# A change to a kernel

A Trainium2 kernel in raw Bass. Each change is traced through the code before it is run; then its result is given, and at the end why.

## The inputs

From the reference program:

~~~python
D_MODEL = 1024
BATCH = 1
SEQ = 512
DEPTH = 2
GRID_W = 64
CTX_LEN = 256
MLA_HEADS = 8
MLA_NOPE = 64
MLA_ROPE = 32
MLA_QK = MLA_NOPE + MLA_ROPE
MLA_V = 64
MLA_Q_RANK = 768
MLA_KV_RANK = 256
MLA_WIDTH = MLA_HEADS * MLA_V
MLA_SCALE = 1.0 / math.sqrt(MLA_QK)
NA_HEADS = 4
NA_HEAD_DIM = 64
NA_WIDTH = NA_HEADS * NA_HEAD_DIM
NA_WIN_R = 8
NA_WIN_C = 16
NA_SCALE = 1.0 / math.sqrt(NA_HEAD_DIM)
POOL_WINDOWS = (2, 4, 8, 16)
POOL_GROUPS = 4
POOL_GROUP_DIM = 64
POOL_WIDTH = POOL_GROUPS * POOL_GROUP_DIM
MIX_WIDTH = MLA_WIDTH + NA_WIDTH + POOL_WIDTH
IN_COLS = MLA_Q_RANK + MLA_KV_RANK + MLA_ROPE + 3 * NA_WIDTH + POOL_WIDTH
D_FF = 2816
N_MOD = 9
ROPE_BASE = 10000.0
Q_BLOCK = 128
EPS = 1e-6
kernel_name = "hybrid_mla_natten_pool_macaron_dit"
_drawn_inputs = setup_inputs
def setup_inputs(seed: int = 0) -> dict:
    key = jax.random.key(seed)
    ks = jax.random.split(key, 24)
    f32 = jnp.float32
    L = DEPTH
    def nrm(k, shape, s):
        return jax.random.normal(k, shape, f32) * s
    return {
        "x": nrm(ks[0], (BATCH, SEQ, D_MODEL), 1.0),
        "c": nrm(ks[1], (BATCH, D_MODEL), 1.0),
        "ctx": nrm(ks[2], (BATCH, CTX_LEN, D_MODEL), 1.0),
        "c_ctx": nrm(ks[3], (D_MODEL,), 1.0),
        "w_mod": nrm(ks[4], (L, D_MODEL, N_MOD * D_MODEL), 0.5 * D_MODEL ** -0.5),
        "b_mod": nrm(ks[5], (L, N_MOD * D_MODEL), 0.02),
        "w_ffn_gate": nrm(ks[6], (L, 2, D_MODEL, D_FF), D_MODEL ** -0.5),
        "w_ffn_up": nrm(ks[7], (L, 2, D_MODEL, D_FF), D_MODEL ** -0.5),
        "w_ffn_down": nrm(ks[8], (L, 2, D_FF, D_MODEL), D_FF ** -0.5),
        "w_in": nrm(ks[9], (L, D_MODEL, IN_COLS), D_MODEL ** -0.5),
        "g_cq": 1.0 + nrm(ks[10], (L, MLA_Q_RANK), 0.05),
        "w_q_up": nrm(ks[11], (L, MLA_Q_RANK, MLA_HEADS * MLA_QK), MLA_Q_RANK ** -0.5),
        "g_ckv": 1.0 + nrm(ks[12], (L, MLA_KV_RANK), 0.05),
        "w_kv_up": nrm(ks[13], (L, MLA_KV_RANK, MLA_HEADS * (MLA_NOPE + MLA_V)), MLA_KV_RANK ** -0.5),
        "g_mla_q": 1.0 + nrm(ks[14], (L, MLA_QK), 0.05),
        "g_mla_k": 1.0 + nrm(ks[15], (L, MLA_QK), 0.05),
        "g_na_q": 1.0 + nrm(ks[16], (L, NA_HEAD_DIM), 0.05),
        "g_na_k": 1.0 + nrm(ks[17], (L, NA_HEAD_DIM), 0.05),
        "na_rpb": nrm(ks[18], (L, NA_HEADS, 2 * NA_WIN_R - 1, 2 * NA_WIN_C - 1), 0.1),
        "w_pool": nrm(ks[19], (L, POOL_GROUPS, POOL_GROUP_DIM, POOL_GROUP_DIM), POOL_GROUP_DIM ** -0.5),
        "pool_scale": 1.0 + nrm(ks[20], (L, POOL_WIDTH), 0.05),
        "w_out": nrm(ks[21], (L, MIX_WIDTH, D_MODEL), MIX_WIDTH ** -0.5),
    }
def setup_inputs(seed=0):
    import zlib
    import numpy as np
    out = dict(_drawn_inputs(seed))
    spreads = {}
    factors = {'ctx': 3.042,
     'g_cq': 8.0,
     'g_ckv': 8.0,
     'g_mla_q': 8.0,
     'g_mla_k': 8.0,
     'g_na_q': 8.0,
     'g_na_k': 8.0,
     'na_rpb': 25.055,
     'pool_scale': 5.949}
    for name, (base, spread) in spreads.items():
        noise = np.random.default_rng([zlib.crc32(name.encode()), seed]).standard_normal(out[name].shape)
        drawn = base * np.exp(spread * noise) if base else spread * noise
        out[name] = __import__('jax').numpy.asarray(drawn.astype(out[name].dtype))
    for name, factor in factors.items():
        out[name] = (out[name] * factor).astype(out[name].dtype)
    return out
~~~

## The kernel

This version passes the check below. Parts that the changes do not touch are left out, as marked.

~~~python
from contextlib import ExitStack
import numpy as np
import concourse.bass as bass
from concourse import mybir
F32 = mybir.dt.float32
F32R = mybir.dt.float32r
ALU = mybir.AluOpType
ACT = mybir.ActivationFunctionType
AX_X = mybir.AxisListType.X
P = 128
D_MODEL = 1024
KD = D_MODEL // P
SEQ, CTX = 512, 256
TOK = SEQ + CTX
PARTS = ((0, SEQ), (SEQ, TOK))
DEPTH = 2
GRID_W = 64
MLA_HEADS, NOPE, ROPE, V_DIM = 8, 64, 32, 64
# ... lines 19 to 21 left out
NA_HEADS, NA_DIM, WIN_R, WIN_C = 4, 64, 8, 16
NA_WIDTH = NA_HEADS * NA_DIM
# ... lines 24 to 35 left out
BIAS_SLOTS = RPB_R - 1
STATS = 6
V_BMOD, V_GCQ, V_GCKV, V_PSC, V_GQ, V_GK, V_GNQ, V_GNK, V_C = 0, 72, 78, 80, 82, 83, 84, 85, 86
# ... lines 39 to 104 left out
MOD_GROUP = 4
# ... lines 106 to 114 left out
def program(nc, x, c, ctx_in, c_ctx, w_mod, b_mod, w_gate, w_up, w_down, w_in, g_cq, w_q_up, g_ckv, w_kv_up,
            g_mla_q, g_mla_k, g_na_q, g_na_k, na_rpb, w_pool, pool_scale, w_out,
            k_ident, k_perm, k_cos, k_sin, k_invcnt, out, na_bias):
    with ExitStack() as ctx:
        def sem(name):
            return ctx.enter_context(nc.semaphore(name))
        base = (nc.sbuf_base + 63) // 64 * 64
        place = {}
        def sb(name, shape, dt, at=None, off=0):
            nonlocal base
            size = int(np.prod(shape[1:])) * 4
            if at is None:
                start, base = base, base + (size + 31) // 32 * 32
            else:
                start = place[at][0] + off
                assert off + size <= place[at][1] + 0, (name, off, size, place[at])
            place[name] = (start, size)
            return nc.alloc_sbuf_tensor_at(name, shape, dt, offset=start)
# ... lines 133 to 143 left out
        sb("sarea", [P, 2 * HALF * TOK], F32)
        s_hi = sb("s_hi", [P, HALF, TOK], F32R, "sarea", 0)
        s_lo = sb("s_lo", [P, HALF, TOK], F32R, "sarea", HALF * TOK * 4)
# ... lines 147 to 151 left out
        q_f = sb("q_f", [P, MLA_HEADS, TOK], F32, "harea", 0)
        k_f = sb("k_f", [P, MLA_HEADS, TOK], F32, "harea", KD * TOK * 4)
        RQ, RK = Q_RANK // P, KV_RANK // P
        cq_hi = sb("cq_hi", [P, RQ, TOK], F32R, "sarea", 0)
        cq_f = sb("cq_f", [P, RQ, TOK], F32, "sarea", RQ * TOK * 4)
        cq_lo = sb("cq_lo", [P, RQ, TOK], F32R, "sarea", RQ * TOK * 4)
        ck_at = 2 * RQ * TOK * 4
        ck_hi = sb("ck_hi", [P, RK, TOK], F32R, "sarea", ck_at)
        ck_f = sb("ck_f", [P, RK, TOK], F32, "sarea", ck_at + RK * TOK * 4)
        ck_lo = sb("ck_lo", [P, RK, TOK], F32R, "sarea", ck_at + RK * TOK * 4)
# ... lines 162 to 172 stand in the diff
        ps = [sb(f"ps{i}", [P, POOLW], F32, "sarea", na_at + (i + 1) * POOLW * 4) for i in range(2)]
        inv_cnt = sb("inv_cnt", [P, POOLW], F32, "sarea", na_at + 3 * POOLW * 4)
        pool_hi = sb("pool_hi", [P, TOK], F32R, "sarea", na_at + 4 * POOLW * 4)
        sb("pbuf", [P, 2 * TOK], F32)
        pt_hi, pt_lo = (sb(n, [P, TOK // P, 4, P], F32R, "wring", 4 * i * TOK * 4) for i, n in enumerate(("pt_hi", "pt_lo")))
        prob = sb("prob", [P, 3, TOK], F32, "wring", 8 * TOK * 4)
        att_set = [[sb(n, [P, TOK], F32R, at, off * TOK * 4) for n, at, off in places]
                   for places in ((("qs_hi0", "sarea", 8), ("qs_lo0", "sarea", 9), ("ks_hi0", "sarea", 10),
                                   ("ks_lo0", "sarea", 11)),
                                  (("qs_hi1", "sarea", 12), ("qs_lo1", "sarea", 13), ("ks_hi1", "pbuf", 0),
# ... lines 183 to 202 left out
        mod_first = sb("mod_first", [P, KD, START_MOD * P], F32, "sarea", 0)
        vrows = sb("vrows", [P, DEPTH, P], F32, "sarea", START_MOD * KD * P * 4)
        vecs = sb("vecs", [P, DEPTH, P], F32)
# ... lines 206 to 209 left out
        pair = [ctx.enter_context(nc.psum_tensor(f"pair{i}", [P, 1024], F32)) for i in range(2)]
        pmid = ctx.enter_context(nc.psum_tensor("pmid", [P, 1024], F32))
        psum2 = ctx.enter_context(nc.psum_tensor("psum2", [P, 1024], F32))
        mod_ps = [pmid[:, 0:2], pmid[:, 512:514]]
        x_loaded, const_loaded = sem("x_loaded"), sem("const_loaded")
        vec_zero, vec_loaded = sem("vec_zero"), sem("vec_loaded")
        gain_scaled = sem("gain_scaled")
        const_set, cs_ready, vec_half_ready = sem("const_set"), sem("cs_ready"), sem("vec_half_ready")
        w_loaded = [sem("w_loaded0"), sem("w_loaded1")]
        w_hi_done, w_lo_done = sem("w_hi_done"), sem("w_lo_done")
        acc_done = sem("acc_done")
        acc_free = [sem("acc_free0"), sem("acc_free1")]
        mod_loaded, mod_step, mod_summed, mod_pair_read = (
            sem(f"mod_{k}") for k in ("loaded", "step", "summed", "pair_read"))
        mod_first_loaded = [sem(f"mod_first_loaded{i}") for i in range(START_MOD // MOD_GROUP)]
        mod_done = sem("mod_done")
        mod_free = [sem("mod_free0"), sem("mod_free1")]
        mv_ready = sem("mv_ready")
        gate_ready = sem("gate_ready")
        n_sq, n_acc, n_sum, n_std, n_rstd = (sem(f"n_{k}") for k in ("sq", "acc", "sum", "std", "rstd"))
        n_bc, n_t, n_hi, n_lo = (sem(f"n_{k}") for k in ("bc", "t", "hi", "lo"))
        s_hi_done = sem("s_hi_done")
        bias_neg, bias_filled, bias_stored = sem("bias_neg"), sem("bias_filled"), sem("bias_stored")
        table_loaded, blk_set, perm_ready = sem("table_loaded"), sem("blk_set"), sem("perm_ready")
        inv_loaded = sem("inv_loaded")
        pads_set, pool_step, pool_hi_done, pool_lo_done = (
            sem(n) for n in ("pads_set", "pool_step", "pool_hi_done", "pool_lo_done"))
        kr_spread, h_sq = sem("kr_spread"), sem("h_sq")
# ... lines 238 to 245 stand in the diff
        s_lo_done = sem("s_lo_done")
        out_staged, out_stored = sem("out_staged"), [sem("out_stored0"), sem("out_stored1")]
        def load(eng, t, src, dst):
            if not (t.stride == 0 and t.const < 2):
                eng.wait_ge(w_lo_done, t.n(-1))
            eng.dma_start(dst, src).then_inc(w_loaded[t.odd], 16)
        def split_hi(eng, t, w, done, raw=w_raw):
            if w == 0:
                return
# ... lines 255 to 257 left out
            eng.activation(w_hi[:, t.odd, 0:w], raw[:, t.odd, 0:w], ACT.Copy).then_inc(w_hi_done, 1)
        def split_lo(eng, t, w, raw=w_raw):
# ... lines 260 to 262 left out
            eng.tensor_tensor(w_lo[:, t.odd, 0:w], raw[:, t.odd, 0:w], w_hi[:, t.odd, 0:w].bitcast(F32),
                              ALU.subtract).then_inc(w_lo_done, 1)
        def read_out(o):
            return o.half(1)
        def product(eng, t, o, chunks, lhs, rhs, cols):
            products(eng, [(t, o, lhs)], chunks, rhs, cols)
        def products(eng, outs, chunks, rhs, cols, before_chunk=None):
            for t, o, _ in outs:
                if t is not None:
                    eng.wait_ge(w_lo_done, t.n(1))
                eng.wait_ge(acc_free[o.odd], o.half())
# ... lines 274 to 307 left out
        def norm_add(eng, q, k):
# ... lines 309 to 311 left out
            eng.tensor_tensor(acc[:, 0:w], acc[:, 0:w], sq[:, k.odd, 0:w], ALU.add).then_inc(n_acc, 1)
# ... lines 313 to 339 left out
        def norm_scale(eng, q, k):
# ... lines 341 to 346 left out
            cols = [(p, a, b) for p, (a, b) in enumerate(PARTS) if a < n["w"]] if n["shift"] else [(0, 0, n["w"])]
            for p, a, b in cols:
                last = eng.scalar_tensor_tensor(sq[:, k % 2, a:b], n["src"](k)[:, a:b], n["scale"](k, p),
                                                n["psum"][:, a:b], ALU.mult, ALU.mult)
# ... lines 351 to 395 left out
        for l in range(DEPTH):
            for b in range(3):
# ... lines 398 to 403 left out
                if b == 1:
                    gain = lambda col: lambda k, p, l=l: vecs[:, l, col + k:col + k + 1]
# ... lines 406 to 417 left out
        def mod_vectors(eng, l, b):
            mod_ready(eng, l * MOD_TILES + (3 * b + 2) * KD)
            for which, group, add in ((0, 3 * b + 1, 1.0), (1, 3 * b, 0.0)):
                u = l * MOD_TILES + group * KD
                for j in range(2):
                    eng.scalar_tensor_tensor(mv[:, which, :, j], mod[:, u:u + KD, j], add,
                                             vecs[:, l, V_BMOD + group * KD:V_BMOD + (group + 1) * KD],
                                             ALU.add, ALU.add).then_inc(mv_ready, 1)
        def gate_vectors(eng, l, b):
            mod_ready(eng, l * MOD_TILES + (3 * b + 3) * KD)
            group, u = 3 * b + 2, l * MOD_TILES + (3 * b + 2) * KD
            bias = vecs if b == 1 else vecs_half
            for j in range(2):
                eng.scalar_tensor_tensor(mv[:, 2, :, j], mod[:, u:u + KD, j], 1.0 if b == 1 else 0.5,
                                         bias[:, l, V_BMOD + group * KD:V_BMOD + (group + 1) * KD],
                                         ALU.mult, ALU.add).then_inc(gate_ready, 1)
# ... lines 434 to 451 left out
        def mod_accumulate(eng, v, part):
# ... lines 453 to 456 left out
            for k in range(part * KD // 2, (part + 1) * KD // 2):
                for j in range(2):
# ... lines 459 to 461 left out
                    else:
                        eng.wait_ge(mod_step, v.n(-PAIR_0) * PAIR_STEPS + (2 * k + j - 1))
                        eng.scalar_tensor_tensor(mod_acc[:, j, :], mod_raw[:, k, :], cs[:, k, j:j + 1],
                                                 mod_acc[:, j, :], ALU.mult, ALU.add).then_inc(mod_step, 1)
# ... lines 466 to 481 left out
        def ff_pe(eng, inst):
            cols = ff_cols(inst)
# ... lines 484 to 554 left out
        def ff_act(eng, inst):
            w = ff_cols(inst)[-1][1]
            eng.preload_act_table_set("silu_and_others")
            for half in range(2):
                n0, o0 = FF_T0[inst] + 30 * half, FF_O0[inst] + 30 * half
                s0 = (2 * inst + half) * HALF
                for a, b, _, _ in FF_SEGS[inst][half]:
                    for i in steps(eng, a, b):
                        t, o, s = Nth(i, 2, n0), Nth(i, 2, o0), Nth(i, 1, s0)
                        eng.wait_ge(acc_done, o.n(1))
                        eng.activation(sg[:, 0:w], pair[o.odd][:, 0:w], ACT.Silu).then_inc(acc_free[o.odd], 1)
                        split_hi(eng, t + 2, width(n0 + 2, 2, a, b), o)
                        eng.wait_ge(acc_free[(o + 1).odd], read_out(o + 1))
                        eng.activation(s_hi[:, bass.ds(i, 1), 0:w].rearrange("p a t -> p (a t)"), sf[:, 0:w],
                                       ACT.Copy).then_inc(s_hi_done, 1)
# ... lines 570 to 573 left out
                for a, b in ((0, 3), (3, 4)):
                    for i in steps(eng, a, b):
                        for j in range(2):
# ... lines 577 to 581 left out
                            if squares:
                                eng.wait_ge(acc_free[o.odd], read_out(o))
# ... lines 584 to 586 left out
        def residual(eng, o, d, cols):
# ... lines 588 to 593 left out
            last.then_inc(acc_free[o.odd], 1)
        def ff_dve(eng, inst):
            cols = ff_cols(inst)
            w = cols[-1][1]
            l, fi = divmod(inst, 2)
            for half in range(2):
                n0, o0 = FF_T0[inst] + 30 * half, FF_O0[inst] + 30 * half
                s0 = (2 * inst + half) * HALF
                for a, b, _, v0 in FF_SEGS[inst][half]:
                    for i in steps(eng, a, b):
# ... lines 604 to 610 left out
                        eng.wait_ge(acc_free[o.odd], read_out(o))
                        eng.tensor_tensor(sf[:, 0:w], pair[(o + 1).odd][:, 0:w], sg[:, 0:w],
                                          ALU.mult).then_inc(acc_free[(o + 1).odd], 1)
                        eng.wait_ge(s_hi_done, s.n(1))
                        eng.tensor_tensor(s_lo[:, bass.ds(i, 1), 0:w].rearrange("p a t -> p (a t)"), sf[:, 0:w],
                                          s_hi[:, bass.ds(i, 1), 0:w].bitcast(F32).rearrange("p a t -> p (a t)"),
                                          ALU.subtract).then_inc(s_lo_done, 1)
# ... lines 618 to 629 left out
                for a, b in ((0, 3), (3, 4)):
                    for i in steps(eng, a, b):
                        for j in range(2):
                            t, o = Nth(i, 2, n0 + 2 * HALF + j), Nth(i, 2, o0 + 2 * HALF + j)
                            residual(eng, o, Nth(i, 2, j).n(), cols)
# ... lines 635 to 638 left out
                            if squares:
                                norm_add(eng, X_NORM[NEXT_BLOCK[inst]], Nth(i, 2, j))
                            if urgent:
                                split_lo(eng, t + 2, w_next)
                if last:
                    mod_pair_out(eng, Nth(0, 1, extra or last))
        def mo(l, kind, c=0):
            return Nth(0, 1, MIX_O0[l] + MIX_OUT[kind, c])
        def mix_outs(l, n):
# ... lines 648 to 653 stand in the diff
            eng.wait_ge(w_lo_done, t.n(1))
            eng.wait_ge(acc_free[o.odd], o.half())
            for at, tc in enumerate(range(3 * half, 3 * half + 3)):
                dst = at * 2 * P
                out = pair[o.odd][:, dst:dst + 2 * P].rearrange("p (a b) -> p a b", a=2)
                for k in range(chunks):
                    (ah, al), (wh, wl) = stat(k, tc), moving(k)
                    d = out if wh.shape[1] == 2 else pair[o.odd][:, dst:dst + 2 * P].rearrange("p (a b) -> p a b", a=4)
                    eng.matmul(d, ah, wh, start=k == 0, stop=False)
# ... lines 663 to 665 left out
        def head_sum(eng, s, o, rows, cols_ap, rot=None):
            n = cols_ap.shape[-1]
            eng.wait_ge(h_sq, s.n(1))
            for tc in range(TOK // P):
                at = TOK + tc * n
                last = eng.matmul(pair[o.odd][:, at:at + n], hs[0:rows, s.odd, tc * P:(tc + 1) * P], cols_ap,
# ... lines 672 to 686 left out
        def head_square(eng, s, o, rows):
            if not (s.stride == 0 and s.const < 2):
                eng.wait_ge(h_sum, s.n(-1))
            eng.activation(hs[0:rows, s.odd, :], pair[o.odd][0:rows, 0:TOK], ACT.Square).then_inc(h_sq, 1)
        def head_std(eng, s, o, n, dim):
# ... lines 692 to 695 left out
            eng.activation(hstat[:, s.odd, 0, 0:m], pair[o.odd][:, TOK:TOK + m], ACT.Sqrt, bias=eps[:, 0:1],
                           scale=1.0 / dim).then_inc(acc_free[o.odd], 1)
        def head_rstd(eng, s, o, n):
            eng.wait_ge(acc_free[o.odd], read_out(o))
# ... lines 700 to 714 left out
        def mix_pe(eng, l):
# ... lines 716 to 730 left out
            for n, (kind, c) in enumerate(MIX_ORDER):
                t, outs = Nth(0, 1, t0 + n), mix_outs(l, n)
# ... lines 733 to 761 left out
            def heads_before(e, i=0, x=lambda h: 0):
                h = head_before(e, 1)
                if h is not None:
# ... lines 765 to 768 left out
                    if h == MLA_HEADS:
                        eng.wait_ge(kr_spread, MLA_HEADS * (l + 1))
# ... lines 771 to 807 left out
            cols = y_cols(l)
# ... lines 809 to 845 left out
        def wo_load(eng, l, t, raw=w_raw):
# ... lines 847 to 849 left out
        def mix_sp(eng, l):
# ... lines 851 to 858 left out
            for i in steps(eng, 0, MLA_HEADS // 2):
# ... lines 860 to 866 left out
            for i in range(2):
                for j in range(2):
                    if i:
                        eng.wait_ge(a_max, ATT_C0[l] + 4 * nb + (nb // 2) * (j + 1))
                    eng.dma_start(na_tt[:, j, :], na_bias[l, 2 * i + j]).then_inc(tt_loaded[j], 16)
            eng.wait_ge(a_s, ATT_C0[l] + group_first(l, MLA_HEADS + 1))
            for j in range(2):
                wo_load(eng, l, Nth(j, 1, MIX_T0[l] + T_WO), wo_first)
            eng.wait_ge(a_out, (ATT_C0[l] + 6 * nb) // 2)
            for i in steps(eng, 1, KD // 2):
                for j in range(2):
                    wo_load(eng, l, Nth(i, 2, MIX_T0[l] + T_WO + j))
        def evacuate(eng, o, dst, scale=None):
            eng.wait_ge(acc_done, o.n(1))
            src = pair[o.odd][:, 0:TOK]
            if len(dst.shape) == 3:
                src = src.rearrange("p (a b) -> p a b", a=dst.shape[1])
# ... lines 884 to 899 stand in the diff
            na_outs = [mo(l, "qn", 0), mo(l, "qn", 1), mo(l, "kn", 0), mo(l, "kn", 1)]
            for n, (kind, c) in enumerate(MIX_ORDER):
                t, outs = Nth(0, 1, t0 + n), mix_outs(l, n)
                if MIX_ORDER[n + 1:] and MIX_ORDER[n + 1][0] == "wpool":
                    eng.wait_ge(pool_step, pool_steps(l, MIX_ORDER[n + 1][1] + 1))
                    for a, b, at in ((0, SEQ, 2 * PAD + CTX), (SEQ, TOK, PAD)):
                        eng.activation(pool_hi[:, a:b], ps[0][:, at:at + b - a], ACT.Copy).then_inc(pool_hi_done, 1)
                if kind == "kr":
                    eng.wait_ge(acc_done, outs[0].n(1))
                    eng.activation(kr_f[NOPE:QK, :], pair[outs[0].odd][0:ROPE, 0:TOK], ACT.Copy)\
                       .then_inc(acc_free[outs[0].odd], 1)
# ... lines 911 to 917 stand in the diff
                    head_std(eng, Nth(0, 1, head_step(l, "na", m - 1)), na_outs[m - 1], 2, NA_DIM)
                if (kind, c) == ("vn", 1):
                    for m in range(2):
                        split_hi(eng, t + (1 + m), WIDTHS[t0 + n + 1 + m], outs[-1])
                elif kind != "vn":
                    split_hi(eng, t + 2, WIDTHS[t0 + n + 2], outs[-1])
                if kind in ("cq", "ckv"):
                    o = outs[0]
                    eng.wait_ge(acc_free[o.odd], read_out(o))
# ... lines 927 to 933 left out
            for a, b in ((0, 1), (1, 3), (3, 4)):
                for i in steps(eng, a, b):
                    for j in range(2):
# ... lines 937 to 939 left out
                        eng.activation(chunk_at(q_f, i * 2 + j, TOK), pair[o.odd][0:QK, 0:TOK], ACT.Copy)
# ... lines 941 to 944 left out
            for e in range(MLA_HEADS, len(EVENTS) + 1):
# ... lines 946 to 966 left out
            eng.wait_ge(a_out, y_done(l, 5))
# ... lines 968 to 970 left out
            for a, b in ((0, 3), (3, 4)):
                for i in steps(eng, a, b):
                    for j in range(2):
# ... lines 974 to 977 left out
                        eng.wait_ge(acc_free[o.odd], read_out(o))
# ... lines 979 to 981 left out
        def head_scale(eng, s, which, h, l, first_step):
            x_f, gain = (q_f, V_GQ) if which == "q" else (k_f, V_GK)
            g = vecs[0:QK, l, gain:gain + 1]
# ... lines 985 to 987 left out
            eng.tensor_tensor(rot_s[0:QK, :], pmid[0:QK, s.odd * 512:s.odd * 512 + SEQ], sin[0:QK, :], ALU.mult)\
               .then_inc(h_step, 1)
            eng.scalar_tensor_tensor(head(0, SEQ), head(0, SEQ), g, cos[0:QK, :], ALU.mult, ALU.mult).then_inc(h_step, 1)
            eng.wait_ge(h_step, first_step.n(2))
            eng.tensor_tensor(head(0, SEQ), head(0, SEQ), rot_s[0:QK, :], ALU.add).then_inc(h_step, 1)
            eng.scalar_tensor_tensor(head(SEQ, TOK), head(SEQ, TOK), g, psum2[0:QK, SEQ:TOK], ALU.mult, ALU.mult)\
               .then_inc(h_step, 1)
            eng.wait_ge(h_step, first_step.n(4))
            eng.tensor_tensor(head(0, SEQ), head(0, SEQ), psum2[0:QK, 0:SEQ], ALU.mult).then_inc(h_done, 1)
        def na_scale(eng, l, m):
# ... lines 998 to 1004 stand in the diff
            mod_vectors(eng, l, 1)
            x_norm_dve(eng, X_NORM[l, 1])
            eng.wait_ge(gain_scaled, 2)
            for dst, gain in ((perm_q, V_GQ), (perm_k, V_GK)):
                eng.tensor_scalar(dst[0:QK, :], perm[0:QK, :], vecs[0:QK, l, gain:gain + 1], None, ALU.mult)\
                   .then_inc(perm_ready, 1)
            na_outs = [mo(l, "qn", 0), mo(l, "qn", 1), mo(l, "kn", 0), mo(l, "kn", 1)]
            for n, (kind, c) in enumerate(MIX_ORDER):
                t, outs = Nth(0, 1, t0 + n), mix_outs(l, n)
                if MIX_ORDER[n + 1:] and MIX_ORDER[n + 1][0] == "wpool":
                    eng.wait_ge(pool_hi_done, 2 * (2 * l + MIX_ORDER[n + 1][1] + 1))
                    for a, b, at in ((0, SEQ, 2 * PAD + CTX), (SEQ, TOK, PAD)):
                        last = eng.tensor_tensor(pool_lo[:, a:b], ps[0][:, at:at + b - a],
                                                 pool_hi[:, a:b].bitcast(F32), ALU.subtract)
                    last.then_inc(pool_lo_done, 1)
                if kind == "pool":
                    o = outs[0]
                    eng.wait_ge(acc_done, o.n(1))
                    eng.wait_ge(pads_set, 3 * (2 * l + c + 1))
                    eng.tensor_copy(pu[:, PAD:PAD + CTX], pair[o.odd][:, SEQ:TOK])
                    eng.tensor_copy(pu[:, 2 * PAD + CTX:2 * PAD + CTX + SEQ], pair[o.odd][:, 0:SEQ])\
                       .then_inc(acc_free[o.odd], 1)
                elif kind == "wpool":
                    for g in range(2):
                        o, r = outs[g], slice(g * 64, g * 64 + 64)
                        eng.wait_ge(acc_done, o.n(1))
                        eng.tensor_scalar(yp_f[r, c, :], pair[o.odd][r, 0:TOK], vecs[r, l, V_PSC + c:V_PSC + c + 1],
                                          None, ALU.mult).then_inc(acc_free[o.odd], 1)
                elif kind == "cq":
                    evacuate(eng, outs[0], cq_f[:, c, :])
                elif kind == "ckv":
                    evacuate(eng, outs[0], ck_f[:, c, :])
                elif kind == "vn":
                    o, first = outs[0], Nth(0, 1, t0 + T_Q - 2).odd
                    eng.wait_ge(acc_done, o.n(1))
                    for slot in range(2):
                        cols = slice(((slot - first) % 2) * P, ((slot - first) % 2 + 1) * P)
                        src = pair[o.odd][:, 0:TOK].rearrange("p (a s b) -> p a s b", a=3, b=P)[:, :, slot, :]
                        last = eng.tensor_copy(vn_f[:, 3 * c:3 * c + 3, cols], src)
                    last.then_inc(acc_free[o.odd], 1)
# ... lines 1045 to 1079 left out
            for e in range(MLA_HEADS, len(EVENTS) + 2):
# ... lines 1081 to 1086 left out
                if h is not None:
                    which, at = ("q", h) if h < MLA_HEADS else ("k", h - MLA_HEADS)
                    head_scale(eng, Nth(0, 1, head_step(l, "q", h)), which, at, l, Nth(0, 1, 4 * (2 * MLA_HEADS * l + h)))
            attention_dve(eng, l)
            w, cols = y_cols(l)[-1][1], y_cols(l)
# ... lines 1092 to 1111 left out
        def mix_pool(eng, l):
            done = pool_steps(l, 0)
            for c in range(2):
# ... lines 1115 to 1118 left out
                for at in (0, PAD + CTX, 2 * PAD + CTX + SEQ):
                    eng.memset(pu[:, at:at + PAD], 0.0).then_inc(pads_set, 1)
                o = mo(l, "pool", c)
                eng.wait_ge(acc_free[o.odd], read_out(o))
                eng.wait_ge(pads_set, 3 * (2 * l + c + 1))
                src, cur, lo, hi = pu, 0, 0, POOLW
                for reach in ((1, 1) if c == 0 else (1, 1, 2, 4)):
                    back, ahead = (1, 0) if src is pu else (reach, reach)
                    lo, hi = lo + back, hi - ahead
                    eng.tensor_tensor(ps[cur][:, lo:hi], src[:, lo - back:hi - back], src[:, lo + ahead:hi + ahead],
                                      ALU.add).then_inc(pool_step, 1)
# ... lines 1130 to 1134 left out
                for g in range(2):
                    r = slice(g * 64, g * 64 + 64)
                    eng.tensor_tensor(ps[0][r, a:b], ps[g][r, a:b], inv_cnt[r, a:b], ALU.mult).then_inc(pool_step, 1)
                    done += 1
                eng.wait_ge(pool_step, done)
                eng.tensor_tensor(ps[0][:, a:b], ps[0][:, a:b], pu[:, a:b], ALU.subtract).then_inc(pool_step, 1)
                done += 1
            o = mo(l, "vn", 1)
            eng.wait_ge(acc_done, o.n(1))
            eng.wait_ge(acc_free[mo(l, "kr").odd], read_out(mo(l, "kr")))
            for h in range(MLA_HEADS):
                eng.tensor_copy(k_f[NOPE:QK, h, :], kr_f[NOPE:QK, :]).then_inc(kr_spread, 1)
            attention_pool(eng, l)
# ... lines 1148 to 1154 stand in the diff
            j, q0 = c // per, (c % per) * P
            kind, i = ("mla", pair_n) if pair_n < 4 else ("na", pair_n - 4)
            return kind, i, j, q0, (PARTS if q0 < SEQ else PARTS[1:])
        def n_chunks(l):
            return 6 * att_chunks(l)
        def att_group(l, c):
            kind, i, j, q0, _ = chunk_info(l, c)
            return (2 * i + j, q0 == 0) if kind == "mla" else (MLA_HEADS + i, q0 == 0 and j == 0)
        def group_first(l, g):
            per = att_chunks(l) // 2
            return g * per if g < MLA_HEADS else (MLA_HEADS + 2 * (g - MLA_HEADS)) * per
        GROUPS = MLA_HEADS + 2
        def splits(g):
            qh, ql, kh, kl = att_set[g % 2]
# ... lines 1169 to 1178 stand in the diff
        def latent_parts(l, c):
            return sum(1 for layer in range(l + 1) for x in range(c if layer == l else n_chunks(layer))
                       if chunk_info(layer, x)[3] < SEQ)
        def bias_steps(l, c):
            return sum(2 for layer in range(l + 1) for x in range(c if layer == l else n_chunks(layer))
                       if not own_scores(layer, x))
        Y_ORDER = [0, 1, 2, 3, 6, 7, 4, 5]
        def y_split_at(l, s):
            pair_n, at = divmod(s, att_chunks(l))
            return {1: [0], 2: [1], 3: [2], 4: [3, 6, 7], 5: [4]}.get(pair_n, []) if at == 7 else []
        def y_done(l, k):
            return (ATT_C0[l] + (k + 1) * att_chunks(l)) // 2
        def y_src(k, w):
            return y_f[:, k, 0:w] if k < 6 else yp_f[:, k - 6, 0:w]
        def y_hi(eng, l, k):
            w = y_cols(l)[-1][1]
            eng.activation(h_hi[:, k, 0:w], y_src(k, w), ACT.Copy).then_inc(y_hi_done, 1)
        def wait_if(eng, semaphore, value):
            if value > 0:
                eng.wait_ge(semaphore, value)
        def attention_pe(eng, l):
            c0, n = ATT_C0[l], n_chunks(l)
            for v in (4, 5):
                o = mo(l, "kv", 1) + v
                eng.wait_ge(acc_free[o.odd], read_out(o))
            for s in range(n + 4):
                if s < n:
                    kind, i, j, q0, keys = chunk_info(l, s)
                    g, new = att_group(l, s)
                    qh, ql, kh, kl = att_set[g % 2]
                    rows = slice(0, QK) if kind == "mla" else slice(j * NA_DIM, (j + 1) * NA_DIM)
                    if new:
                        eng.wait_ge(a_lo, ATT_SPLITS * l + splits(g)[0] + len(splits(g)[1]))
                    wait_if(eng, a_exp, c0 + s - 1)
                    for a, b in keys:
                        dst, q = pair[s % 2][:, a:b], slice(q0, q0 + P)
                        eng.matmul(dst, qh[rows, q], kh[rows, a:b], start=True, stop=False)
                        eng.matmul(dst, qh[rows, q], kl[rows, a:b], start=False, stop=False)
                        last = eng.matmul(dst, ql[rows, q], kh[rows, a:b], start=False, stop=True)
                    last.then_inc(a_s, 1)
                if 2 <= s < n + 2:
                    c = s - 2
                    keys = chunk_info(l, c)[4]
                    eng.wait_ge(a_exp, c0 + c + 1)
                    for part, (a, b) in enumerate(PARTS):
# ... lines 1224 to 1227 left out
                        else:
                            wait_if(eng, a_ptl, c0 + c)
                        for k in range(a // P, b // P):
                            last = eng.transpose(pmid[:, k * P:(k + 1) * P], prob[:, c % 3, k * P:(k + 1) * P], ident[:, :])
                        last.then_inc((a_latent_t, a_t)[part], 1)
                if s >= 4:
                    b, part = (s - 4) // 2, s % 2
                    kind, i, j, q0, keys = chunk_info(l, 2 * b)
                    kc = [k for k in range(TOK // P) if k * P >= keys[0][0]]
                    if part == 0:
                        eng.wait_ge(a_ptl, c0 + 2 * b + 2)
                        wait_if(eng, a_out, c0 // 2 + b - 1)
                        eng.wait_ge(a_rsum, c0 + 2 * b + 2)
                        for h in range(2):
# ... lines 1242 to 1255 stand in the diff
            for src, hi, lo in splits(g)[1]:
                eng.activation(hi, src, ACT.Copy).then_inc(a_hi, 1)
        def attention_act(eng, l):
            c0, n = ATT_C0[l], n_chunks(l)
            eng.preload_act_table_set("exp_and_others")
            eng.wait_ge(acc_done, mo(l, "kv", 1).n(6))
            eng.wait_ge(h_done, H_STEPS * (l + 1))
            def split(g):
                attention_split_hi(eng, g)
            for s in range(n + 5):
                for k in y_split_at(l, s):
                    if k < 6:
                        eng.wait_ge(a_out, y_done(l, k))
                    y_hi(eng, l, k)
                if 2 <= s < n + 2:
                    c = s - 2
                    if c >= 4:
                        eng.wait_ge(a_pv, c0 // 2 + (c - 4) // 2 + 1)
                    for a, b in chunk_info(l, c)[4]:
                        if a == 0:
                            eng.wait_ge(a_latent_t, latent_parts(l, c) + 1)
                        else:
                            eng.wait_ge(a_t, c0 + c + 1)
                        eng.activation(pt_hi[:, a // P:b // P, c % 4, :], pmid[:, a:b].rearrange("p (k q) -> p k q", q=P),
                                       ACT.Copy).then_inc(a_latent_hi if a == 0 else a_pth, 1)
                if s >= 6 and s % 2 == 0:
                    b = (s - 6) // 2
# ... lines 1283 to 1289 stand in the diff
                    a, b = keys[0][0], TOK
                    eng.wait_ge(a_max, c0 + s + 1)
                    wait_if(eng, a_t, c0 + s - 2)
                    eng.activation(prob[:, s % 3, a:b], pair[s % 2][:, a:b] if own_scores(l, s) else prob[:, s % 3, a:b],
                                   ACT.Exp, bias=stat[:, s % STATS, 0:1], accum_out=stat[:, s % STATS, 1:2]).then_inc(a_exp, 1)
                if s < n:
                    g, new = att_group(l, s)
                    if new and g + 1 < GROUPS:
                        eng.wait_ge(a_s, c0 + s)
                        split(g + 1)
        def attention_pool(eng, l):
            n, w = n_chunks(l), y_cols(l)[-1][1]
            def split(g):
                first, operands = splits(g)
                for m, (src, hi, lo) in enumerate(operands):
                    eng.wait_ge(a_hi, ATT_SPLITS * l + first + m + 1)
                    eng.tensor_tensor(lo, src, hi.bitcast(F32), ALU.subtract).then_inc(a_lo, 1)
            split(0)
            for s in range(n):
# ... lines 1309 to 1311 left out
                for k in y_split_at(l, s):
                    eng.wait_ge(y_hi_done, KD * l + Y_ORDER.index(k) + 1)
                    eng.tensor_tensor(h_lo[:, k, 0:w], y_src(k, w), h_hi[:, k, 0:w].bitcast(F32), ALU.subtract)\
                       .then_inc(y_lo_done, 1)
        def attention_dve(eng, l):
            c0, n = ATT_C0[l], n_chunks(l)
            for s in range(n + 5):
                if s < n:
                    kind, i, j, q0, keys = chunk_info(l, s)
                    a, b = keys[0][0], TOK
                    scores = pair[s % 2][:, a:b]
                    eng.wait_ge(a_s, c0 + s + 1)
                    if not own_scores(l, s):
                        first = (BIAS_SLOTS // 2 - 1 - 2 * (q0 // P)) * GRID_W
                        if q0 == 0:
                            eng.wait_ge(tt_loaded[j], 16 * (2 * l + i + 1))
                        eng.wait_ge(a_t, c0 + s - 2)
                        eng.tensor_tensor(prob[:, s % 3, 0:SEQ], pair[s % 2][:, 0:SEQ], na_tt[:, j, first:first + SEQ],
                                          ALU.add).then_inc(a_bias, 1)
                        eng.tensor_copy(prob[:, s % 3, SEQ:TOK], pair[s % 2][:, SEQ:TOK]).then_inc(a_bias, 1)
                        eng.wait_ge(a_bias, bias_steps(l, s) + 2)
                        scores = prob[:, s % 3, :]
                    eng.tensor_reduce(stat[:, s % STATS, 0:1], scores, AX_X, ALU.max, negate=True).then_inc(a_max, 1)
                if 1 <= s <= n:
                    c = s - 1
                    eng.wait_ge(a_exp, c0 + c + 1)
                    if c >= STATS:
                        eng.wait_ge(a_pv, c0 // 2 + (c - STATS) // 2 + 1)
                    eng.reciprocal(stat[:, c % STATS, 2:3], stat[:, c % STATS, 1:2]).then_inc(a_rsum, 1)
                if s >= 6 and s % 2 == 0:
                    b = (s - 6) // 2
                    kind, i, j, q0, _ = chunk_info(l, 2 * b)
# ... lines 1344 to 1350 stand in the diff
                        if a == 0:
                            eng.wait_ge(a_latent_hi, latent_parts(l, c) + 1)
                        else:
                            eng.wait_ge(a_pth, c0 + c + 1)
# ... lines 1355 to 1360 stand in the diff
        block = ctx.enter_context(nc.Block())
        def first_mod_load(eng, n):
            cols = slice(n * MOD_GROUP * P, (n + 1) * MOD_GROUP * P)
            eng.dma_start(mod_first[:, :, cols], w_mod[0].rearrange("(k p) m -> p k m", p=P)[:, :, cols])\
               .then_inc(mod_first_loaded[n], 16)
        @block.sync
        def _(sp):
            sp.dma_start(ident[:, :], k_ident).then_inc(const_loaded, 16)
            sp.wait_ge(vec_zero, 1)
            sp.dma_start(vrows[V_C:V_C + KD, 0, :], c.rearrange("a (k p) -> (a k) p", p=P)).then_inc(vec_loaded, 16)
            sp.dma_start(vrows[V_C + KD:V_C + 2 * KD, 0, :], c_ctx.rearrange("(k p) -> k p", p=P))\
              .then_inc(vec_loaded, 16)
            for l in range(DEPTH):
# ... lines 1374 to 1378 left out
                for row, v in ((V_GNQ, g_na_q), (V_GNK, g_na_k)):
                    for a in (0, NA_DIM):
                        sp.dma_start(vrows[row:row + 1, l, a:a + NA_DIM], v[l:l + 1, :]).then_inc(vec_loaded, 16)
# ... lines 1382 to 1384 left out
            for dst, src in ((cos, k_cos), (sin, k_sin), (perm, k_perm)):
                sp.dma_start(dst[0:QK, :], src).then_inc(table_loaded, 16)
            for n in range(0, START_MOD // MOD_GROUP, 2):
                first_mod_load(sp, n)
            first_loads(sp, blocks[0])
            for b, following in zip(blocks, blocks[1:] + [None]):
# ... lines 1391 to 1402 left out
        def _(pool):
# ... lines 1404 to 1422 left out
            for par in range(2):
                slots = slice(1 - par, 1 - par + BIAS_SLOTS)
                for lh in steps(pool, 0, heads):
                    first, n = WIN_C // 2, GRID_W - WIN_C + 1
                    at = windows[par, lh, first, 0, 0]
                    dst = bass.AP(at.tensor, at.offset, [[BIAS_SLOTS * GRID_W + 1, n], [GRID_W, BIAS_SLOTS], [1, WIN_C]])
                    row = table[lh, slots, WIN_C - 1 - WIN_C // 2:2 * WIN_C - 1 - WIN_C // 2]
                    src = bass.AP(row.tensor, row.offset, [[0, n], [RPB_C, BIAS_SLOTS], [1, WIN_C]])
                    pool.dma_start(dst, src).then_inc(bias_stored, 16)
# ... lines 1432 to 1440 left out
        def _(pe):
            pe.wait_ge(const_loaded, 16)
            pe.wait_ge(vec_loaded, 16 * N_VEC)
            for l in range(DEPTH):
                pe.transpose(pair[l][:, 0:P], vrows[:, l, :], ident[:, :]).then_inc(acc_done, 1)
            pe.wait_ge(x_loaded, 16 * (TOK // P))
            for tc in range(TOK // P):
                o = 2 + tc
                pe.wait_ge(acc_free[o % 2], o // 2)
# ... lines 1450 to 1467 left out
            for tc in range(SEQ // P):
                o = o_final + tc
                if tc == 0:
                    for e in (0, 1):
                        pe.wait_ge(acc_free[(o_final + e) % 2], (o_final + e) // 2)
                pe.wait_ge(acc_free[o % 2], o // 2)
# ... lines 1474 to 1478 left out
        def _(act):
            for n in range(1, START_MOD // MOD_GROUP, 2):
                first_mod_load(act, n)
            act.wait_ge(acc_free[0], 1)
            for j in range(2):
                act.activation(cs[:, :, j], vecs[:, 0, V_C + j * KD:V_C + (j + 1) * KD], ACT.Silu).then_inc(cs_ready, 1)
            act.wait_ge(const_set, 2)
            for o in range(DEPTH, N_START):
                act.wait_ge(acc_free[o % 2], o // 2 + 1)
# ... lines 1488 to 1499 left out
        def _(dve):
            for l in range(DEPTH):
                dve.wait_ge(acc_done, l + 1)
                dve.tensor_copy(vecs[:, l, :], pair[l][:, 0:P]).then_inc(acc_free[l], 1)
            for tc in range(TOK // P):
                o = 2 + tc
                dve.wait_ge(acc_done, o + 1)
                dve.tensor_copy(xT[:, :, tc * P:(tc + 1) * P], pair[o % 2][:, :].rearrange("p (k t) -> p k t", k=KD))\
                   .then_inc(acc_free[o % 2], 1)
            dve.wait_ge(acc_free[0], 1)
            dve.wait_ge(acc_free[1], 1)
            dve.tensor_scalar(vecs_half[:, :, :], vecs[:, :, :], 0.5, None, ALU.mult).then_inc(vec_half_ready, 1)
            dve.wait_ge(vec_half_ready, 1)
            for col, scale in ((V_GQ, MLA_SCALE), (V_GNQ, NA_SCALE)):
                gains = vecs[:, :, col:col + 1].rearrange("p l a -> p (l a)")
                dve.tensor_scalar(gains, gains, scale, None, ALU.mult).then_inc(gain_scaled, 1)
# ... lines 1516 to 1533 left out
            for tc in range(SEQ // P):
# ... lines 1535 to 1538 left out
                dve.tensor_copy(out_rows[:, tc % 2, :], pair[o % 2][:, :]).then_inc(out_staged, 1)
                dve.wait_ge(out_staged, tc + 1)
                dve.sem_inc(acc_free[o % 2], 1)
# ... lines 1542 to 1567 left out
def kernel(**inputs):
# ... lines 1569 to 1572 left out
    for name, value in [(n, inputs[n]) for n in _INS] + list(constants().items()):
        a = np.ascontiguousarray(value)
        arrays[f"in_{name}"] = a
        args.append(nc.dram_tensor(f"in_{name}", a.shape, mybir.dt.from_np(a.dtype), kind="ExternalInput").ap())
    args.append(nc.dram_tensor("out", (1, SEQ, D_MODEL), F32, kind="ExternalOutput").ap())
    args.append(nc.dram_tensor("na_bias", (DEPTH, NA_HEADS, P, BIAS_SLOTS * GRID_W), F32, kind="Internal").ap())
    program(nc, *args)
    return run_bass_kernel_spmd(nc, [arrays], core_ids=[0]).results[0]["out"]
~~~

## The check

Each version is built for the chip and then run in the instruction-level simulator with its race detector on. The run must end, and the outputs must be finite and agree with the reference within bounds. A version can fail by a data race, a semaphore race, a deadlock, NaN or inf, wrong values, a read of memory that it has not written, or a refusal by the build. The simulator fills memory that was never written with NaN and refuses most reads of bytes that still belong to an earlier tile. The race detector takes semaphore waits and drains, with what follows from them, as order. Queue order serves between TensorE's matmuls and transposes, except in the row-tile case below; on another engine it does not order a compute instruction's write after an earlier compute instruction's read, whatever the distance. It also counts as data races, when nothing orders them, two engines on one PSUM bank and 32-partition quadrant, reads included; two matmuls from different row tiles of one tiling mode into one bank and quadrant; and two Pool instructions in which different Q7 cores both read or both write the same 16 partitions, the cores being counted from each operand's start partition. A wait on an engine's compute instruction covers its earlier compute instructions. Most reads of SBUF or PSUM bytes last written under another tensor's name are refused, padding included.

## Change 1, to the kernel above

~~~diff
--- before.py
+++ after.py
@@ -162,11 +162,10 @@
         na_at = ck_at + 2 * RK * TOK * 4
         na_f = sb("na_f", [P, 4, TOK], F32, "sarea", na_at)
         vn_f = sb("vn_f", [P, TOK // P, NA_WIDTH], F32, "sarea", na_at + 4 * TOK * 4)
-        v_hi = sb("v_hi", [P, TOK // P, MLA_HEADS * V_DIM], F32R, "sarea", 0)
-        v_lo = sb("v_lo", [P, TOK // P, MLA_HEADS * V_DIM], F32R, "sarea", 4 * TOK * 4)
+        v_cat = sb("v_cat", [P, TOK // P, MLA_HEADS, 2 * V_DIM], F32R, "sarea", 0)
         y_f = sb("y_f", [P, 6, TOK], F32, "harea", KD * TOK * 4)
-        vn_hi = sb("vn_hi", [P, TOK // P, NA_WIDTH], F32R, "sarea", 14 * TOK * 4)
-        vn_lo = sb("vn_lo", [P, TOK // P, NA_WIDTH], F32R, "sarea", na_at + 4 * TOK * 4)
+        vn_cat = [sb(f"vn_cat{i}", [P, TOK // P, 2, 2 * NA_DIM], F32R, "sarea", at)
+                  for i, at in enumerate((14 * TOK * 4, na_at))]
         wo_first = sb("wo_first", [P, 2, KD * P], F32, "sarea", 8 * TOK * 4)
         pu = sb("pu", [P, POOLW], F32, "sarea", na_at)
         pool_lo = sb("pool_lo", [P, TOK], F32R, "sarea", na_at)
@@ -238,8 +237,8 @@
         h_sum, h_rstd, h_bc, h_step, h_done = (sem(f"h_{k}") for k in ("sum", "rstd", "bc", "step", "done"))
         w_loaded_pool = sem("w_loaded_pool")
         a_hi, a_lo, v_hi_done = sem("a_hi"), sem("a_lo"), sem("v_hi_done")
-        a_s, a_max, a_exp, a_rsum, a_copied, a_t, a_pth, a_ptl, a_pv, a_out, a_bias = (
-            sem(f"a_{k}") for k in ("s", "max", "exp", "rsum", "copied", "t", "pth", "ptl", "pv", "out", "bias"))
+        a_s, a_max, a_exp, a_rsum, a_copied, a_joined, a_t, a_pth, a_ptl, a_pv, a_out, a_bias = (
+            sem(f"a_{k}") for k in ("s", "max", "exp", "rsum", "copied", "joined", "t", "pth", "ptl", "pv", "out", "bias"))
         a_latent_t, a_latent_hi, a_latent_lo = (sem(f"a_latent_{k}") for k in ("t", "hi", "lo"))
         tt_loaded = [sem("tt_loaded0"), sem("tt_loaded1")]
         y_hi_done, y_lo_done, y_last_done = sem("y_hi_done"), sem("y_lo_done"), sem("y_last_done")
@@ -648,6 +647,8 @@
             kind, c = MIX_ORDER[n]
             return [mo(l, "y", 2 * c), mo(l, "y", 2 * c + 1)] if kind == "wpool" else [mo(l, kind, c)]
         H_STEPS = 4 + 2 * MLA_HEADS
+        def na_slot(m):
+            return 2 * (m % 2) + m // 2
         def head_step(l, what, h=0):
             return H_STEPS * l + {"na": 0, "q": 4, "k": 4 + MLA_HEADS}[what] + h
         def swapped_product(eng, t, o, half, chunks, stat, moving):
@@ -884,16 +885,17 @@
             eng.tensor_copy(dst, src).then_inc(acc_free[o.odd], 1)
         def values(l, m):
             o = mo(l, "kv", m // 2) + (4 + m % 2)
-            blocks, cols = slice(3 * (m % 2), 3 * (m % 2) + 3), slice((m // 2) * 2 * P, (m // 2 + 1) * 2 * P)
-            return o, pair[o.odd][:, 0:TOK].rearrange("p (a b) -> p a b", a=3), (slice(0, P), blocks, cols)
+            at = v_cat[:, 3 * (m % 2):3 * (m % 2) + 3, (m // 2) * 4:(m // 2) * 4 + 4, :]
+            return o, pair[o.odd][:, 0:TOK].rearrange("p (a h d) -> p a h d", a=3, d=V_DIM), at
         def values_hi(eng, l, m):
             o, src, at = values(l, m)
             eng.wait_ge(acc_done, o.n(1))
-            eng.activation(v_hi[at], src, ACT.Copy).then_inc(v_hi_done, 1)
+            eng.activation(at[:, :, :, 0:V_DIM], src, ACT.Copy).then_inc(v_hi_done, 1)
         def values_lo(eng, l, m):
             o, src, at = values(l, m)
             eng.wait_ge(v_hi_done, MLA_HEADS // 2 * l + m + 1)
-            eng.tensor_tensor(v_lo[at], src, v_hi[at].bitcast(F32), ALU.subtract).then_inc(acc_free[o.odd], 1)
+            eng.tensor_tensor(at[:, :, :, V_DIM:], src, at[:, :, :, 0:V_DIM].bitcast(F32), ALU.subtract)\
+               .then_inc(acc_free[o.odd], 1)
         def mix_act(eng, l):
             t0 = MIX_T0[l]
             x_norm_act(eng, X_NORM[l, 1])
@@ -911,7 +913,7 @@
                 if kind in ("qn", "kn"):
                     m = c + 2 * (kind == "kn")
                     eng.wait_ge(acc_done, outs[0].n(1))
-                    eng.activation(na_f[:, m, :], pair[outs[0].odd][:, 0:TOK], ACT.Copy)
+                    eng.activation(na_f[:, na_slot(m), :], pair[outs[0].odd][:, 0:TOK], ACT.Copy)
                     head_square(eng, Nth(0, 1, head_step(l, "na", m)), outs[0], P)
                 m = NA_STEPS.get((kind, c), 0)
                 if 1 <= m <= 4:
@@ -998,7 +1000,8 @@
             s = head_step(l, "na", m)
             gain = V_GNQ if m < 2 else V_GNK
             eng.wait_ge(h_bc, s + 1)
-            eng.scalar_tensor_tensor(na_f[:, m, :], na_f[:, m, :], vecs[:, l, gain:gain + 1], psum2[:, 0:TOK],
+            at = na_f[:, na_slot(m), :]
+            eng.scalar_tensor_tensor(at, at, vecs[:, l, gain:gain + 1], psum2[:, 0:TOK],
                                      ALU.mult, ALU.mult).then_inc(h_done, 1)
         def mix_dve(eng, l):
             t0 = MIX_T0[l]
@@ -1148,7 +1151,7 @@
         def att_chunks(l):
             return 12 if l < DEPTH - 1 else 8
         ATT_C0 = [0, 6 * 12]
-        ATT_SPLITS = 21
+        ATT_SPLITS = 2 * MLA_HEADS + 6
         def chunk_info(l, c):
             pair_n, c = divmod(c, att_chunks(l))
             per = att_chunks(l) // 2
@@ -1169,10 +1172,10 @@
             if g < MLA_HEADS:
                 return 2 * g, [(q_f[0:QK, g, :], qh[0:QK, :], ql[0:QK, :]), (k_f[0:QK, g, :], kh[0:QK, :], kl[0:QK, :])]
             i = g - MLA_HEADS
-            out = [(na_f[:, i, :], qh[:, :], ql[:, :]), (na_f[:, i + 2, :], kh[:, :], kl[:, :])]
-            if i == 0:
-                out.append((vn_f[:, :, :], vn_hi[:, :, :], vn_lo[:, :, :]))
-            return 2 * MLA_HEADS + 3 * i, out
+            value = vn_f[:, :, i * P:(i + 1) * P].rearrange("p a (h d) -> p a h d", h=2)
+            return 2 * MLA_HEADS + 3 * i, [(na_f[:, na_slot(i), :], qh[:, :], ql[:, :]),
+                                           (na_f[:, na_slot(i + 2), :], kh[:, :], kl[:, :]),
+                                           (value, vn_cat[i][:, :, :, 0:NA_DIM], vn_cat[i][:, :, :, NA_DIM:])]
         def own_scores(l, c):
             kind, _, _, q0, _ = chunk_info(l, c)
             return kind == "mla" or q0 >= SEQ
@@ -1242,14 +1245,13 @@
                             at = (b % 2) * 512 + (2 + h) * P
                             eng.matmul(psum2[:, at:at + P], stat[:, (2 * b + h) % STATS, 2:3].broadcast_to([P, P]),
                                        ident[:, :], start=True, stop=True)
-                    vh, vl = (v_hi, v_lo) if kind == "mla" else (vn_hi, vn_lo)
+                    value = v_cat[:, :, 2 * i + j, :] if kind == "mla" else vn_cat[i][:, :, j, :]
                     dst = psum2[:, (b % 2) * 512:(b % 2) * 512 + 2 * P].rearrange("p (c q) -> p c q", c=2)
                     slots = slice(2 * (b % 2), 2 * (b % 2) + 2)
                     for k in kc[:len(kc) // 2] if part == 0 else kc[len(kc) // 2:]:
                         ph, pl = pt_hi[:, k, slots, :], pt_lo[:, k, slots, :]
-                        eng.matmul(dst, vh[:, k, i * P:(i + 1) * P], ph, start=k == kc[0], stop=False)
-                        eng.matmul(dst, vh[:, k, i * P:(i + 1) * P], pl, start=False, stop=False)
-                        last = eng.matmul(dst, vl[:, k, i * P:(i + 1) * P], ph, start=False, stop=k == kc[-1])
+                        eng.matmul(dst, value[:, k, :], ph, start=k == kc[0], stop=False)
+                        last = eng.matmul(dst, value[:, k, :], pl, start=False, stop=k == kc[-1])
                     if part:
                         last.then_inc(a_pv, 1)
         def attention_split_hi(eng, g):
@@ -1283,7 +1285,7 @@
                     kind, i, j, q0, _ = chunk_info(l, 2 * b)
                     r, bank = slice(j * 64, j * 64 + 64), (b % 2) * 512
                     eng.wait_ge(a_pv, c0 // 2 + b + 1)
-                    eng.activation(y_f[r, i if kind == "mla" else 4 + i, q0:q0 + 2 * P], psum2[r, bank:bank + 2 * P],
+                    eng.activation(y_f[r, i if kind == "mla" else 4 + i, q0:q0 + 2 * P], psum2[0:64, bank:bank + 2 * P],
                                    ACT.Copy).then_inc(a_copied, 1)
                 if s < n:
                     kind, i, j, q0, keys = chunk_info(l, s)
@@ -1344,7 +1346,7 @@
                     r, bank = slice(j * 64, j * 64 + 64), (b % 2) * 512
                     y = y_f[r, i if kind == "mla" else 4 + i, q0:q0 + 2 * P]
                     eng.wait_ge(a_copied, c0 // 2 + b + 1)
-                    eng.tensor_tensor(y, y, psum2[r, bank + 2 * P:bank + 4 * P], ALU.mult).then_inc(a_out, 1)
+                    eng.tensor_tensor(y, y, psum2[64:128, bank:bank + 2 * P], ALU.add).then_inc(a_joined, 1)
                 if 2 <= s < n + 2:
                     c = s - 2
                     for a, b in chunk_info(l, c)[4]:
@@ -1355,6 +1357,9 @@
                         eng.tensor_tensor(pt_lo[:, a // P:b // P, c % 4, :], pmid[:, a:b].rearrange("p (k q) -> p k q", q=P),
                                           pt_hi[:, a // P:b // P, c % 4, :].bitcast(F32), ALU.subtract)\
                            .then_inc(a_latent_lo if a == 0 else a_ptl, 1)
+                if s >= 6 and s % 2 == 0:
+                    eng.wait_ge(a_joined, c0 // 2 + b + 1)
+                    eng.tensor_tensor(y, y, psum2[r, bank + 2 * P:bank + 4 * P], ALU.mult).then_inc(a_out, 1)
         blocks = ["ff0", "mix0", "ff1", "ff2", "mix1", "ff3"]
         bias_dmas = 2 * (DEPTH * NA_HEADS + WIN_C - 1)
         o_final = O_END
~~~

### Trace

1. The diff, hunk by hunk.
   - Buffers: `v_hi`/`v_lo` become `v_cat` at offset 0 of `sarea`. `vn_hi`/`vn_lo` become `vn_cat[0]` at 14·TOK·4 and `vn_cat[1]` at `na_at`.
   - Semaphores: `a_joined` is added.
   - `na_slot` is added. The qn/kn copy, `na_scale` and `splits` use it to index `na_f`.
   - `values`, `values_hi` and `values_lo` write hi and lo halves inside `v_cat`.
   - `ATT_SPLITS` goes from 21 to 22; `splits(9)` gains a third operand.
   - `attention_pe`: three value matmuls per k become two, with a 128-column `value`, into `psum2`.
   - `attention_act`: the copy to `y_f` reads `psum2[0:64]`.
   - `attention_dve`: the multiply becomes an add from `psum2[64:128]` that signals `a_joined`. A new block after the `pt_lo` block waits on `a_joined`, multiplies and signals `a_out`.

2. Space, in units of TOK·4 bytes. `RQ` is 6 and `RK` is 2, from ranks 768 and 256, so `ck_at` is 12 and `na_at` is 16. `v_cat` holds 6·8·128 = 6144 elements, which is 8 units (0..8), the range of the old pair. Each `vn_cat` holds 6·2·128 = 1536 elements, 2 units: 14..16 and 16..18. `vn_f` keeps 20..22. Nothing extends past `sarea`.

3. Does `vn_cat[1]` at 16..18 overwrite live `na_f` data? `na_slot` maps m = 0,1,2,3 to 0,2,1,3, so slots 0 and 1 hold q and k of pair 0, read by `splits(8)`; slots 2 and 3 (18..20) hold pair 1. The overwrite is in `split(9)`. On ACT it follows the exp of the first chunk of group 8, which has `eng.wait_ge(a_max, c0 + s + 1)`. That needs `a_s` at c0+s+1, and PE issues that chunk only after `a_lo` reaches 22·l + 16 + 3. All Pool reads of slots 0 and 1, and through `a_hi` the ACT reads, are therefore ordered before the write. The Pool write of the lo half waits on `a_hi` behind it. This overlay is safe.

4. Split counts. Groups 0 to 7 give 2 operands each, 16 in all; group 8 starts at 16 with 3, group 9 at 19 with 3, total 22 = `2 * MLA_HEADS + 6`. The PE wait for group 9 is 22·l + 22 and Pool supplies exactly that. The counts agree in both layers.

5. Is `v_cat` fully written, and after cq is dead? For m = 0..3 the blocks are 0..2 or 3..5 and the heads 0..3 or 4..7; `values_hi` fills columns 0:64 and `values_lo` 64:128 of each. ACT now also writes units 6..8, where `cq_lo` lay. It waits `acc_done` of a kv output. The full PE order is left out; if the q products precede kv, as the old write of 0..4 over `cq_hi` also required, that wait covers their reads. The patterns have three free dimensions, and the source splits 768 into 3·4·64. The shapes match.

6. Value product. `value[:, k, :]` is [128, 128], with hi in columns 0:64 and lo in 64:128. Rows 0:64 of `psum2` receive vh·(ph+pl) and rows 64:128 receive vl·(ph+pl). Their sum is the old three terms plus vl·pl, so the values hold. Head 2i+j of `v_cat` and head j of `vn_cat[i]` match the old columns i·P + j·64.

7. Operand legality. For j = 1, ACT reads PSUM partitions 0..63 and writes SBUF 64..127; the existing `kr_f[NOPE:QK, :]` copy makes the same kind of shift. The DVE add takes one SBUF and one PSUM input. The Trainium skill page on VectorE places the start-partition comparison on SBUF inputs, and the PSUM page allows at most one PSUM tensor input, so both instructions stand.

8. PSUM bank order. Bank b%2 is read by ACT after `a_pv`, then by DVE after `a_copied`. PE returns to it at pair b+2, after `wait_if(eng, a_out, c0 // 2 + b - 1)` evaluated for that later pair. `a_out` now sits on the final multiply, the last reader. The order holds, provided that multiply is reached.

9. The new DVE block: `eng.wait_ge(a_joined, c0 // 2 + b + 1)`. What is `b` at that line? The loop body has three uses of the name.
   - `b = (s - 6) // 2` in the first `s >= 6` block.
   - `for a, b in chunk_info(l, c)[4]:` in the `pt_lo` block, which lies between the two and shares the function's scope.
   - The new wait, which does not set `b` again.

10. By hand at l = 0, c0 = 0, n = 72, s = 6. The first block sets b = 0, waits `a_copied` ≥ 1 and issues the add with `a_joined` += 1. `2 <= 6 < 74` holds, so c = 4; chunk 4 has q0 = 512, because att_chunks is 12, per is 6 and (4 % 6)·128 = 512. `chunk_info` returns `PARTS[1:]`, that is ((512, 768),), and the loop leaves b = 768. The new wait becomes `a_joined` ≥ 0 + 768 + 1 = 769. At that point `a_joined` can be at most 1.

11. Could the count ever be met? Only the DVE add increments `a_joined`, once per pair: 36 in layer 0 and 24 in layer 1, 60 in all. DVE itself stands at the wait, so no further add is issued. A middle trip, s = 40, has c = 38, q0 = 256 and both PARTS, and also ends with b = 768. At s = 74 and s = 76 the `pt_lo` block is skipped and `b` is right, but those trips are never reached. `y`, `r` and `bank` keep their right values, since the loop rebinds only `a` and `b`.

12. Consequence. DVE stops at s = 6, and `a_out` never reaches 1. PE at pair b = 2 waits `a_out` ≥ 1, ACT runs out of `a_max`, and the final output is never produced. The wait is a Python integer fixed when the program is built, so every schedule meets it.

13. Weighing. The overlays, split counts, operand shapes and bank order close on the printed lines, with the PE order of the q and kv products left out. The rebound `b` is certain, in the first layer's attention, and blocks the run before any value is compared. The forecast is a hang on `a_joined`.

Verdict before the run: it deadlocks (chance of passing: 2 in 100).

### Result

The version deadlocked.

~~~text
DeadlockException: Deadlock detected!
simulate(): machine quiescent with 23 timeline(s) still parked — deadlock:
  core 0 I-1292: parked on SemWait { wait: SyncWait { sync_type: semaphore, id: 157, ant_name: Some("a_hi"), wait_mode: sem_ge_imm, wait_value: Some(7), wait_reg: None }, receive_overhead_ns: 35 }
  core 0 I-13474: parked on SemWait { wait: SyncWait { sync_type: semaphore, id: 161, ant_name: Some("a_max"), wait_mode: sem_ge_imm, wait_value: Some(8), wait_reg: None }, receive_overhead_ns: 4 }
  core 0 I-17102: parked on SemWait { wait: SyncWait { sync_type: semaphore, id: 165, ant_name: Some("a_joined"), wait_mode: sem_ge_imm, wait_value: Some(769), wait_reg: None }, receive_overhead_ns: 7 }
[cut]
~~~

## Trying a fix

Steps 9 and 10 found this fault: I-17102 parks on `a_joined` at 769, which is 0 + 768 + 1 with the rebound `b`. `a_max` at 8 and `a_hi` at 7 are waits starved behind it. The message is cut. The repair computes the pair number from `s` at the wait.

~~~diff
--- before.py
+++ after.py
@@ -1359,5 +1359,5 @@
                            .then_inc(a_latent_lo if a == 0 else a_ptl, 1)
                 if s >= 6 and s % 2 == 0:
-                    eng.wait_ge(a_joined, c0 // 2 + b + 1)
+                    eng.wait_ge(a_joined, c0 // 2 + (s - 6) // 2 + 1)
                     eng.tensor_tensor(y, y, psum2[r, bank + 2 * P:bank + 4 * P], ALU.mult).then_inc(a_out, 1)
         blocks = ["ff0", "mix0", "ff1", "ff2", "mix1", "ff3"]
~~~

The wait now asks for 1 at s = 6 and for one more at each pair, which the preceding add supplies. The later `a_out` still precedes PE's return to the bank two pairs on, and the transposes that its trip needs are ones that PE issues before that return. The remaining risk lies in `v_cat` over the old `cq_lo`, whose PE order is left out, and the shifted partitions. Both appear sound. Chance of passing: 88 in 100.

The patched version passed the check.

The pass confirms that the threshold was the only fault the check could find: `(s - 6) // 2` makes the same pair number at build time, whatever the inner loop leaves in `b`. The patch cures the fault and gives up neither an overlap nor a part of the change. It does not settle the behaviour on a chip, where the patched version was not run. No other printed wait reads a rebound `b`.

## Why change 1 failed

The rule is Python name scope, visible in the code: a `for` target stays bound after its loop, and these loops unroll while the program is built, so the wait holds whatever integer the name has then. Before the change the pair number was used only ahead of that inner loop, which protected it. The threshold is an immediate in the program, so a chip would hang as well (not run).

The trace in hindsight. The forecast of a deadlock was right. Steps 9 and 10 decided it.

Step 9, "three uses of the name", undercounts: the `s < n` block also binds `a, b = keys[0][0], TOK`, and the `a_copied` wait reads `b`.

Step 12, "PE at pair b = 2 waits `a_out` ≥ 1", is not where PE stops. At s = 8 two waits on `a_ptl` for 6 stand ahead of it, first `wait_if(eng, a_ptl, c0 + c)` at c = 6 before the transposes, then 2·2 + 2 in the value block, and DVE has given only 5 (chunks 0 to 4).

Step 5 rested on left-out PE order. The patched version keeps the same overlays, split counts and operands, and its pass settles those doubts for the simulator.

To carry over. When code is moved or added below an inner loop in a Python-unrolled kernel, check whether that loop rebinds a name that the code reads, in a wait's threshold or in an index, and compute the emitted number for the first trip.
